# A change to a kernel

A Trainium2 kernel in raw Bass. Each change is traced through the code before it is run; then its result is given, and at the end why.

## The inputs

From the reference program:

~~~python
D_MODEL = 1024
BATCH = 1
SEQ = 256
DEPTH = 2
N_MEM = 256
N_MIXERS = 2
D_MIX = D_MODEL
XA_HEADS = 4
XA_HEAD_DIM = D_MODEL // 16
D_XA = XA_HEADS * XA_HEAD_DIM
D_TOK = D_MIX - D_XA
CONV_WIDTH = 3
ML_HEADS = 4
ML_HEAD_DIM = D_TOK // ML_HEADS
ML_CHUNK = 64
QK_CONV_WIDTH = 4
D_FF = 256 * int(math.ceil(8 * D_MODEL / 3 / 256))
LN_EPS = 1e-5
DEEPNORM_ALPHA = (2.0 * DEPTH) ** 0.25
DEEPNORM_BETA = (8.0 * DEPTH) ** -0.25
N_CONV_LAYERS = (DEPTH + 1) // 2
N_MLSTM_LAYERS = DEPTH // 2
D_IN_CONV = 3 * D_TOK + D_XA
D_IN_MLSTM = 4 * D_TOK + 2 * ML_HEADS + D_XA
DEPTH_2 = 1
CHUNK = 64
MAX_STREAM_CHUNKS = 64
POOL_WINDOWS = (2, 4, 8, 16)
POOL_GROUPS = len(POOL_WINDOWS)
D_POOL = D_MODEL // 2
POOL_GW = D_POOL // POOL_GROUPS
D_CONV = D_MODEL // 2
CONV_WIDTH_2 = 31
N_HEADS = 8
QK_NOPE = 64
QK_ROPE = 32
V_HEAD = 64
Q_LORA = 384
KV_LORA = 256
ROPE_THETA = 10000.0
Q_BLOCK = 128
N_BRANCH = 3
OFF_CONV = D_POOL
OFF_Q = OFF_CONV + 2 * D_CONV
N_EXPERTS = 16
def setup_inputs(seed=0):
    out = dict(first_inputs(seed))
    for name, value in second_inputs(seed + 1).items():
        if name != "x":
            out[name + "_2"] = value
    return out
def setup_inputs(seed=0):
    import zlib
    import numpy as np
    out = dict(_drawn_inputs(seed))
    spreads = {}
    factors = {'head_norm_g': 4.162,
     'b_gate_2': 2.727,
     'conv_b_2': 3.393,
     'conv_ln_g_2': 3.398,
     'conv_ln_b_2': 8.0,
     'q_norm_g_2': 8.0,
     'kv_norm_g_2': 4.369,
     'ln2_b_2': 2.796,
     'pool_scale_2': 5.841}
    for name, (base, spread) in spreads.items():
        noise = np.random.default_rng([zlib.crc32(name.encode()), seed]).standard_normal(out[name].shape)
        drawn = base * np.exp(spread * noise) if base else spread * noise
        out[name] = jnp.asarray(drawn.astype(out[name].dtype))
    for name, factor in factors.items():
        out[name] = (out[name] * factor).astype(out[name].dtype)
    return out
~~~

## The kernel

This version passes the check below. Parts that the changes do not touch are left out, as marked.

~~~python
import collections
import math
from contextlib import ExitStack
import numpy as np
import concourse.bass as bass
from concourse import mybir
from concourse.alu_op_type import AluOpType as ALU
D = 1024
T = 256
FF = 2816
NEXP = 16
NG = 4
# ... lines 13 to 17 left out
TILE = 2048
# ... lines 19 to 22 left out
    def ffn(gate, up, down, gi, ui, di, chunks, up0, late=None):
# ... lines 24 to 33 left out
    def rows(name, idx, blocks, n0, n1, step=2):
# ... lines 35 to 88 left out
    return tiles
def tile_width(t):
# ... lines 91 to 97 stand in the diff
    POFF[_n] = (_o, _o + _w)
    _o += _w
# ... lines 100 to 104 left out
FIXED = 4
RANKED = NEXP - FIXED
# ... lines 107 to 111 left out
KIND = (2, 0, 0, 0, 1, 2)
ROOM = 4 * [32] + [96] + 6 * [64] + 5 * [32]
# ... lines 114 to 120 stand in the diff
    return (v, n, j) == (0, JOBS - 1, 5)
def job_columns(n):
    return sorted({q for _, _, q in PIECES[n]})
# ... lines 124 to 137 left out
def expert_tiles(gated):
    order = []
# ... lines 140 to 156 left out
        self.sem, self.step, self.value, self.after, self.dry = sem, step, 0, {}, True
    def up(self, *events):
        self.value += self.step
        for event in events:
            self.after[event] = self.value
        return self.sem, self.step
    def at(self, *event):
        return self.sem, self.after.get(event, self.step) if self.dry else self.after[event]
# ... lines 165 to 167 left out
        self.after[event] = self.value
# ... lines 169 to 174 left out
    def wait_ge(self, sem, value):
        if self.met.get(id(sem), 0) < value:
            self.e.wait_ge(sem, value)
            self.met[id(sem)] = value
# ... lines 179 to 192 left out
    def tile(self, look=LOOK):
        self.upto(self.taken + look)
        self.taken += 1
# ... lines 196 to 212 left out
def blocks(ap, n):
    return ap.rearrange("p (b n) -> p b n", n=n)
# ... lines 215 to 217 left out
def part_cuts(t):
    kb = t[3] - t[2]
# ... lines 220 to 223 left out
    def __init__(self, ar, at=0):
        self.ar, self.at = ar, at
    def take(self, n):
        self.at += n
        assert self.at <= AR, self.at
        return self.ar[:, self.at - n:self.at]
def program(nc, A, out):
    f32, f32r, i32 = mybir.dt.float32, mybir.dt.float32r, mybir.dt.int32
    ACT = mybir.ActivationFunctionType
    X = mybir.AxisListType.X
    ctx = ExitStack()
    with ctx:
# ... lines 236 to 248 left out
        xe = nc.alloc_sbuf_tensor_at("xe", [128, 2, 8, T], f32, offset=xs_at)
# ... lines 250 to 252 left out
        hf = sb("hf", [128, 2, 2, T])
        hs_at = -(-nc.sbuf_base // 32) * 32
        hhi = sb("hhi", [128, 2, 2, T], f32r)
        hlo = sb("hlo", [128, 2, 2, T], f32r)
        hs = nc.alloc_sbuf_tensor_at("hs", [128, TILE], f32, offset=hs_at)
# ... lines 258 to 265 stand in the diff
        ve = sb("ve", [128, 2])
        rstd = sb("rstd", [128, 2])
# ... lines 268 to 275 left out
        def P(name, a=0, b=None):
            lo, hi = POFF[name]
            return par[:, lo + a:(hi if b is None else lo + b)]
        ident = P("ident")
        gbv = gb[:, :, :].rearrange("p a d -> p (a d)")
        pe, act, dve, pool = [Signal(sem(n)) for n in ("s_pe", "s_act", "s_dve", "s_pool")]
# ... lines 282 to 287 left out
        slot_in = [Signal(sem(f"s_slot{i}"), 16) for i in range(WSLOTS + len(ONCE))]
        late_in = [[Signal(sem(f"s_late{k}{i}"), 16) for i in range(4)] for k in range(2)]
        par_in, brow_in, pos_in, x_in, mem_in, p_in, gb_in, gbin_in, hn_in, out_in = [
# ... lines 291 to 294 left out
        router_in = Signal(sem("s_router"), 16)
# ... lines 296 to 303 left out
        prior = [i - NR if i >= NR else None for i in range(main_tiles)]
        out2_0 = next(i for i, t in enumerate(tiles) if t[0] == "w_out_2")
        etiles = [expert_tiles(v == 0) for v in range(PASSES)]
# ... lines 307 to 314 left out
        place = {}
# ... lines 316 to 334 left out
        arena = Arena(ar)
# ... lines 336 to 341 left out
        arena = Arena(ar)
# ... lines 343 to 364 left out
        arena = Arena(ar)
# ... lines 366 to 393 left out
        S = [up_wsum[:, 0:384], up_wsum[:, 384:768], tmp.rearrange("p s n -> p (s n)")[:, 0:384]]
# ... lines 395 to 398 left out
        sq = zc[:, :, 0:256]
        pTr = kT[:, 0, :, :]
        def held(i):
            return [hold[h * NS + i % NS][:, :] for h in range(2)]
# ... lines 403 to 408 stand in the diff
        wslots += [held(out2_0 + 2)[1], *held(out2_0 + 3), raw[slot[out2_0 + 1]][:, :], *held(m_ple)]
# ... lines 410 to 416 stand in the diff
        earlier = arena.take(128)
        allone = arena.take(128)
# ... lines 419 to 421 left out
        wr = blocks(arena.take(128), NEXP)
        rv = arena.take(32 * 6).rearrange("p (s t n) -> p s t n", s=6, t=2)
        aff, sel_r, s3, s4, oh2, desc = [rv[:, i, :, :] for i in range(6)]
        oh1 = arena.take(32).rearrange("p (t n) -> p t n", t=2)
        gk = arena.take(8).rearrange("p (t g) -> p t g", t=2)
        by_expert = arena.take(6 * 16).rearrange("p (s n) -> p s n", n=16)
        by_column = arena.take(6 * 16).rearrange("p (s n) -> p s n", n=16)
# ... lines 429 to 440 stand in the diff
        flag = arena.take(4)
# ... lines 442 to 449 left out
        tok_hi, tok_lo = [z[:, :, :].rearrange("p b n -> p (b n)").rearrange("p (t d) -> p t d", t=2) for z in (mhi, mlo)]
# ... lines 451 to 465 left out
        def tensor(e):
# ... lines 467 to 469 left out
            def mm(o, l, rr, start, stop):
                return e.matmul(o, l, rr, start=start, stop=stop)
            def tr(o, i, n):
                return e.transpose(o, i, ident[0:n, 0:n])
            class Tile:
# ... lines 475 to 483 left out
                def used(self):
                    return ("tile", self.i)
            def claim(b, *key):
                if b in holder:
                    need.wait_ge(*emptied(holder[b]))
                holder[b] = key
                place[key] = bank_t[b]
                return bank_t[b]
            def bank(*key):
                st["bank"] += 1
                return claim((st["bank"] - 1) % 4, *key)
# ... lines 495 to 511 left out
            def pair(key, w, hi, lo, wait, m=128):
# ... lines 513 to 515 left out
                ins.then_inc(*pe.up(("bank", key), w.used()))
            def parted(key, w, wait):
                for j in range(2):
# ... lines 519 to 528 left out
                    ins.then_inc(*pe.up(("bank", (*key, j)), *([w.used()] if j else [])))
            def parted_early(key, w, wait):
# ... lines 531 to 542 left out
                for j in range(2):
                    ins[j].then_inc(*pe.up(("bank", (*key, j)), *([w.used()] if j else [])))
# ... lines 545 to 629 left out
            def turn_x(n, t, q):
                b = bank("turn", n, t, q)
                need.wait_ge(*dve.at("x", n, t, q))
                for k in range(4):
                    kb = 4 * q + k
                    ins = tr(b[:, 128 * k:128 * k + 128], x[:, t, 128 * kb:128 * kb + 128], 128)
                ins.then_inc(*pe.up(("bank", ("turn", n, t, q)), ("turned", n, t)))
            def turned(n, t):
                for q in range(2):
                    turn_x(n, t, q)
# ... lines 640 to 819 left out
            for i, wdt in ((0, 512), (1, 256)):
                w = Tile("w_uq_2", 512 * i)
                for t in range(2):
                    rows_of(w, t, mhi[:, 4:7, :], mlo[:, 4:7, :], 0, [(y[2 * t + i][:, 0:wdt], 0, wdt)], True, True,
                            lambda k: need.wait_ge(*dve.at("latT", 1, 1)), [[("uq", i), w.used()]] if t else ())
# ... lines 825 to 828 left out
            for t in range(2):
                rows_of(w, t, hhi[:, 0, :, :], hlo[:, 0, :, :], 0, [(y[2 * t + i][:, :], 512 * i, 512 * i + 512) for i in range(2)], True, True,
                        lambda k: need.wait_ge(*dve.at("latT", 1, 1)), [[("y", "ukv", t, 0)], [("y", "ukv", t, 1)] + ([w.used()] if t else [])])
            gate = {"n": 0}
            def gate_half():
# ... lines 834 to 839 left out
                ins.then_inc(*pe.up(("bank", ("gate", n, j, f)), *([w.used()] if f else [])))
            def project(name, hi, lo, wait, banks):
                for j in range(2):
# ... lines 843 to 846 left out
                    ins.then_inc(*pe.up(("projected", name, j), w.used()))
# ... lines 848 to 868 left out
            def turn_p(h):
# ... lines 870 to 873 left out
                ins.then_inc(*pe.up(("bank", ("pT", h))))
            def values(h):
# ... lines 876 to 881 left out
                need.wait_ge(*act.at("pT", h))
# ... lines 883 to 897 left out
            ins.then_inc(*pe.up(("bank", ("mean",))))
# ... lines 899 to 901 left out
            need.wait_ge(*act.at("sq"))
# ... lines 903 to 909 left out
            mm(b[:, 0:256], ones, dg, True, True).then_inc(*pe.up(("bank", ("rstd",))))
            assert gate["n"] == 24
            project("mla_proj_2", mhi[:, 0:4, :], mlo[:, 0:4, :], lambda k: need.wait_ge(*dve.at("headsT", 1)),
                    [claim(4 + j, "y", "mla", j) for j in range(4)])
            project("conv_proj_2", mhi[:, 4:8, :], mlo[:, 4:8, :], lambda k: need.wait_ge(*dve.at("convT")),
# ... lines 915 to 929 stand in the diff
                b = place["pleg", c]
                i = enumber[0]["gate", 0, c]
                need.wait_ge(*slot_in[i_slot(0, i)].at("we", 0, i))
                w = blocks(wslots[i_slot(0, i)], T)
# ... lines 934 to 955 stand in the diff
                need.wait_ge(*pool.at("earlier"))
                mm(b[:, 0:16], earlier, oh1[:, 0, :], True, True)
                mm(b[:, 16:32], earlier, oh1[:, 1, :], True, False)
                mm(b[:, 16:32], allone, oh1[:, 0, :], False, True)
                mm(b[:, 32:48], allone, oh1[:, 0, :], True, False)
                mm(b[:, 32:48], allone, oh1[:, 1, :], False, True).then_inc(*pe.up(("bank", ("places",))))
            def spread():
                b = bank("placesT")
                need.wait_ge(*dve.at("columns"))
# ... lines 965 to 972 stand in the diff
                def weights_in(n, q, j, width=D):
                    i = enumber[v][n, q, j]
                    need.wait_ge(*slot_in[i_slot(v, i)].at("we", v, i))
# ... lines 976 to 985 stand in the diff
                            for z, src in enumerate((tok_hi, tok_lo)):
# ... lines 987 to 999 left out
                def up(n, j):
                    if j == 0:
                        claim(4 + 2 * (n % 2), "egate", v, n)
                        claim(5 + 2 * (n % 2), "eup", v, n)
                    out = [place["egate", v, n], place["eup", v, n]]
                    c0 = group_at(n)
                    ws = [(p0, p1, weights_in(n, q, j)) for p0, p1, q in PIECES[n]]
                    need.wait_ge(*s.act.at("gx", v, group_of(n), j))
                    for k in (2 * j, 2 * j + 1):
                        for z in range(2):
                            for p0, p1, w in ws:
                                ins = mm(out[z][p0:p1, :], xes[group_of(n) % 2][:, k, c0 + p0:c0 + p1], w[:, k % 2, 512 * z:512 * z + 512], k == 0, k == 7)
                    ins.then_inc(*s.pe.up(("used", v, n, j), *([("up", v, n)] if j == 3 else [])))
# ... lines 1013 to 1025 left out
                def down(n, i):
# ... lines 1027 to 1035 left out
                    ins.then_inc(*s.pe.up(("bank", ("ey", v, n, i)), ("used", v, n, j)))
# ... lines 1037 to 1115 left out
        def scalar(e):
            need = Need(e)
            def took(key):
                return ("empty", key)
# ... lines 1120 to 1134 left out
            def from_bank(key, o, i, *events, **k):
                need.wait_ge(*pe.at("bank", key))
                copy(o, i(place[key]), **k).then_inc(*act.up(took(key), *events))
# ... lines 1138 to 1182 left out
            def turned(n, t, qs=(0, 1)):
                for q in qs:
                    need.wait_ge(*pe.at("bank", ("turn", n, t, q)))
                    if n == 7:
                        need.wait_ge(*wlo_made.at(out2_0 + 2, len(part_cuts(tiles[out2_0 + 2])) - 2))
                        copy(xT7[:, 4 * q:4 * q + 4, 128 * t:128 * t + 128],
                             blocks(place["turn", n, t, q][:, :], 128)).then_inc(*act.up(took(("turn", n, t, q)), ("xT7", t, q)))
                        continue
                    copy(xhi[:, 4 * q:4 * q + 4, 128 * t:128 * t + 128],
                         blocks(place["turn", n, t, q][:, :], 128)).then_inc(*act.up(("xhi", n, q, t)))
# ... lines 1193 to 1398 left out
            def latents_turned():
                for n, blks in enumerate(LATENT_BANKS):
                    need.wait_ge(*pe.at("bank", ("latentT", n)))
                    for f, (i, k) in enumerate(blks):
                        copy(mhi[:, 4 + k, :] if i == 0 else hhi[:, 0, k, :], place["latentT", n][:, 256 * f:256 * f + 256],
                             scale=P(("q_g", "kv_g")[i], k, k + 1)).then_inc(*act.up(("lathi", i, k)))
# ... lines 1405 to 1420 left out
            for t in range(2):
# ... lines 1422 to 1427 left out
                copy(kf[:, t, :, 64:96], kr[:, t, :].unsqueeze(1).to_broadcast([128, 8, 32])).then_inc(*act.up(("kf", t)))
            gate = {"n": 0}
            def gate_half():
# ... lines 1431 to 1436 left out
                e.activation(gate_t[n][j][:, 256 * f:256 * f + 256], place["gate", n, j, f][:, 0:256], ACT.Identity if n else ACT.Sigmoid,
                             bias=P("b_gate", blk, blk + 1)).then_inc(*act.up(("gate", n, j), took(("gate", n, j, f))))
            def gate_sigmoid(n, j):
                o = gate_t[n][j]
                need.wait_ge(*act.at("gate", n, j))
                e.activation(o, o, ACT.Sigmoid).then_inc(*act.up(("gates", n, j)))
            for n in range(8):
                gate_half()
                if n == 1:
                    for i in range(2):
                        need.wait_ge(*pe.at("bank", ("poolw", i)))
                        for g in (2 * i, 2 * i + 1):
                            copy(mhi[:, g, :], place["poolw", i][:, 256 * (g % 2):256 * (g % 2) + 256],
                                 scale=P("pool_scale", g, g + 1)).then_inc(*act.up(("poolhi", i)))
# ... lines 1451 to 1478 left out
            need.wait_ge(*dve.at("centred"))
            e.activation(sq, ca, ACT.Square).then_inc(*act.up(("sq",)))
# ... lines 1481 to 1487 left out
            for k in range(4):
                e.activation(ca[:, k, :], ca[:, k, :], ACT.Silu, bias=P("conv_lb", k, k + 1),
                             scale=P("conv_g", k, k + 1)).then_inc(*act.up(("ca", k)))
# ... lines 1491 to 1500 left out
            e.dma_start(pTr, blocks(A["pT"][:, :], T)).then_inc(*p_in.up(("pT",)))
# ... lines 1502 to 1508 left out
            need.wait_ge(*p_in.at("pT"))
# ... lines 1510 to 1515 stand in the diff
            def embedded(t, n):
                from_bank(("ple", t, n), pp[:, t, 512 * n:512 * n + 512], flat, ("pp", t, n))
            def tokens(t):
                need.wait_ge(*dve.at("x", 7, t, 1))
                copy(tok_hi[:, t, :], x[:, t, :]).then_inc(*act.up(("tokhi", t)))
            def gate_part(c):
                need.wait_ge(*pe.at("bank", ("pleg", c)))
# ... lines 1523 to 1537 stand in the diff
                def gather(G):
                    w_ = 128 * len(group_jobs(G))
# ... lines 1540 to 1555 left out
                def take(n, i):
                    need.wait_ge(*s.pe.at("bank", ("ey", v, n, i)))
                    if n:
                        need.wait_ge(*s.pe.at("back", v, n - 1, i, 1))
                    copy(y_hi[:, 512 * i:512 * i + 512], place["ey", v, n, i][:, :]).then_inc(*s.act.up(("yhi", v, n, i)))
# ... lines 1561 to 1604 left out
        def vector(e):
            need = Need(e)
            def took(key):
                return ("empty", key)
# ... lines 1609 to 1621 left out
            def rest(lo, src, hi, event, scale=None):
                need.wait_ge(*act.at(*event))
                if scale is None:
                    return e.tensor_tensor(lo, src, hi.bitcast(f32), ALU.subtract)
                return e.scalar_tensor_tensor(out=lo, in0=src, scalar=scale, in1=hi.bitcast(f32), op0=ALU.mult, op1=ALU.subtract)
            def then(ins, *events):
                ins.then_inc(*dve.up(*events))
                need.wait_ge(*dve.now())
# ... lines 1630 to 1660 left out
                        then(e.tensor_tensor(corr[j], corr[j], place["up", f, c, j][:, 0:256], ALU.add), took(("up", f, c, j)))
# ... lines 1662 to 1673 left out
            def add(n, t, h, tag, half):
                y = place["y", tag, 2 * t + h]
                need.wait_ge(*pe.at("y", tag, t, h))
                alpha = ALPHA1 if n < 6 else ALPHA2
                e.scalar_tensor_tensor(out=half_of(r7 if n == 7 else r, t, h), in0=half_of(x, t, h), scalar=2 * alpha if half else alpha, in1=y[:, :],
                                       op0=ALU.mult, op1=ALU.add,
                                       accum_out=rsum[:, t, h:h + 1]).then_inc(*dve.up(("r", n, t, h), took(("y", tag, 2 * t + h))))
            def mean(n, t):
                need.wait_ge(*dve.at("r", n, t, 1))
                e.tensor_scalar(nmu[:, t:t + 1], rsum[:, t, 0:1], rsum[:, t, 1:2], -1.0 / D, ALU.add,
                                ALU.mult).then_inc(*dve.up(("nmu", n, t)))
            def sums(n, t, tag, half):
                add(n, t, 0, tag, half)
                add(n, t, 1, tag, half)
                mean(n, t)
            def centre(n, t, gbt, loaded):
                need.wait_ge(*loaded)
                need.wait_ge(*dve.at("nmu", n, t))
                e.scalar_tensor_tensor(out=x[:, t, :], in0=(r7 if n == 7 else r)[:, t, :], scalar=nmu[:, t:t + 1], in1=gbt[:, 0:D], op0=ALU.add,
                                       op1=ALU.mult).then_inc(*dve.up(("centred", n, t)))
            def variance(n, t):
                eps = 4 * LN_EPS if n in TWICE else LN_EPS
                need.wait_ge(*act.at("sq", n, t))
                e.tensor_scalar(ve[:, t:t + 1], dev[:, t:t + 1], 1.0 / D, eps, ALU.mult, ALU.add).then_inc(*dve.up(("ve", n, t)))
            def scaled(n, t, gbt, dst=x):
                need.wait_ge(*dve.at("centred", n, t))
                need.wait_ge(*pool.at("rstd", n, t))
                for h in range(2):
                    sums_too = {} if dst is x else {"accum_out": rsum[:, t, h:h + 1]}
                    e.scalar_tensor_tensor(out=half_of(dst, t, h), in0=half_of(x, t, h), scalar=rstd[:, t:t + 1],
                                           in1=gbt[:, D + 512 * h:D + 512 * h + 512], op0=ALU.mult, op1=ALU.add,
                                           **sums_too).then_inc(*dve.up(("x", n, t, h), ("r", n + 0.5, t, h)))
            def turned(n, t, qs=(0, 1)):
                for q in qs if n != 7 else ():
                    rest(xlo[:, 4 * q:4 * q + 4, 128 * t:128 * t + 128], blocks(place["turn", n, t, q][:, :], 128),
                         xhi[:, 4 * q:4 * q + 4, 128 * t:128 * t + 128],
                         ("xhi", n, q, t)).then_inc(*dve.up(("xT", n, q, t), took(("turn", n, t, q))))
            def layer_norm(n, tag, half, loaded, fill=(), opening=False):
# ... lines 1712 to 1750 left out
                    ins = e.tensor_scalar(ang[:, t, :], P("invf"), posf[:, t:t + 1], None, ALU.mult)
# ... lines 1752 to 1822 left out
                        ins = e.tensor_scalar(gs[:, i, :], b[32 * i:32 * i + 4, 0:256], P("b_gates", 0, 1)[32 * i:32 * i + 4], None,
                                              ALU.add)
# ... lines 1825 to 1893 left out
            layer_norm(1, ("ffn", 0), True, gb_in.at("gb", 0), [lambda: w.tile(1), lambda: w.tile(1)])
# ... lines 1895 to 1898 left out
            layer_norm(3, ("ffn", 1), True, gb_in.at("gb", 2), [lambda: w.tile(1)], opening=True)
            ffn(2, True)
            layer_norm(4, ("ffn", 2), True, gb_in.at("gb", 3), [lambda: w.tile(1)])
# ... lines 1902 to 2012 left out
            for n in range(8):
                gate_half()
                if n == 1:
                    for g in range(4):
                        rest(mlo[:, g, :], place["poolw", g // 2][:, 256 * (g % 2):256 * (g % 2) + 256], mhi[:, g, :], ("poolhi", g // 2),
                             P("pool_scale", g, g + 1)).then_inc(*dve.up(("poolT", g), *([took(("poolw", g // 2))] if g % 2 else [])))
# ... lines 2019 to 2026 left out
            def scores(h):
                i = h % 3
                need.wait_ge(*pe.at("bank", ("scores", h)))
                need.wait_ge(*pe.at("bank", ("pT", h - 3) if h > 2 else ("poolw", 1)))
# ... lines 2031 to 2047 left out
            need.wait_ge(*pe.at("bank", ("mean",)))
            e.tensor_tensor(ca, ca, place["mean",][:, 0:256].unsqueeze(1).to_broadcast([128, 4, 256]),
                            ALU.subtract).then_inc(*dve.up(("centred",), took(("mean",))))
# ... lines 2051 to 2062 left out
            need.wait_ge(*pe.at("bank", ("rstd",)))
            need.wait_ge(*dve.at("centred"))
            e.tensor_tensor(ca, ca, place["rstd",][:, 0:256].unsqueeze(1).to_broadcast([128, 4, 256]),
                            ALU.mult).then_inc(*dve.up(("normed",), took(("rstd",))))
            rest(mlo[:, 4:8, :], ca, mhi[:, 4:8, :], ("convhi",)).then_inc(*dve.up(("convT",)))
# ... lines 2068 to 2073 left out
            for i in range(2):
# ... lines 2075 to 2081 left out
                for j in (2 * i, 2 * i + 1):
                    rest(mlo[:, 2 * j:2 * j + 2, :], mgb[:, 2 * j:2 * j + 2, :], mhi[:, 2 * j:2 * j + 2, :],
# ... lines 2084 to 2093 stand in the diff
                then(e.tensor_reduce(m_, src, X, ALU.max))
                then(e.tensor_tensor(oh, src, m_.unsqueeze(2).to_broadcast([128, 2, n]), ALU.is_equal))
                need.wait_ge(*pool.at("desc"))
                then(e.tensor_tensor(oh, oh, dd, ALU.mult))
# ... lines 2098 to 2104 stand in the diff
                e.tensor_tensor(pr[:, :, 0:3], sg4[:, :, 0:3], sg4[:, :, 1:4], ALU.add)
                e.tensor_tensor(pr[:, :, 3:5], sg4[:, :, 0:2], sg4[:, :, 2:4], ALU.add)
                then(e.tensor_tensor(pr[:, :, 5:6], sg4[:, :, 0:1], sg4[:, :, 3:4], ALU.add))
                then(e.tensor_reduce(gsc.rearrange("p t g -> p (t g)"), pr, X, ALU.max))
# ... lines 2109 to 2126 left out
            def placing(first_jobs):
                b = place["places",]
                need.wait_ge(*pe.at("bank", ("places",)))
                posm = by_expert[:, 0:2, :]
                then(e.scalar_tensor_tensor(out=posm, in0=blocks(b[:, 0:32], 16), scalar=1e4, in1=oh1, op0=ALU.add, op1=ALU.mult))
                e.tensor_copy(by_expert[:, 4, :], b[:, 32:48])
                then(e.tensor_scalar(posm, posm, 1e4, None, ALU.subtract))
                need.wait_ge(*pool.at("desc"))
# ... lines 2135 to 2140 stand in the diff
                     took(("places",)))
                square = [128, RANKED, RANKED]
                then(e.tensor_tensor(order, key.unsqueeze(1).to_broadcast(square), key.unsqueeze(2).to_broadcast(square), ALU.is_gt))
                then(e.tensor_reduce(rank, order, X, ALU.add))
                then(e.tensor_tensor(order, rank.unsqueeze(1).to_broadcast(square), slot_row[:, 0:RANKED].unsqueeze(2).to_broadcast(square),
                                     ALU.is_equal))
                for s0, s1, event in ((4, 6, "counted"), (0, 4, "columns")):
# ... lines 2148 to 2153 left out
                    if event == "counted":
# ... lines 2155 to 2158 left out
                        e.tensor_scalar(flag[:, 1:2].bitcast(i32), flag[:, 0:1], 0.5, None, ALU.is_gt).then_inc(*dve.up(("flag",)))
# ... lines 2160 to 2162 left out
            def experts(v, s, part=range(JOBS + 1), amid=None):
# ... lines 2164 to 2197 left out
                def take(n, i):
                    need.wait_ge(*s.act.at("yhi", v, n, i))
                    c0, c1 = 512 * i, 512 * i + 512
                    e.tensor_tensor(y_lo[:, c0:c1], place["ey", v, n, i][:, :], y_hi[:, c0:c1].bitcast(f32),
                                    ALU.subtract).then_inc(*s.dve.up(("ysplit", v, n, i), took(("ey", v, n, i))))
                def add(n, i):
                    if n == JOBS - 1 and v in (0, PASSES - 1):
                        return
                    for t in range(2):
                        need.wait_ge(*s.pe.at("back", v, n, i, t))
                        xa = half_of(x, t, i)
                        if n or v > 1:
                            need.wait_ge(*s.dve.at("added", t, *((v, n - 1) if n else (v - 1, JOBS - 1)), i))
                        elif v:
                            need.wait_ge(*s.dve.at("added", t))
                        else:
                            need.wait_ge(*dve.at("token", t))
                            need.wait_ge(*pe.at("turned", 7, t))
                        if v == 0 and n == max(GATE_AT):
                            need.wait_ge(*dve.at("enriched", t))
                        if n or v:
                            ins = e.tensor_tensor(xa, xa, place["back", v, n, i, t][:, :], ALU.add)
                        else:
                            ins = e.scalar_tensor_tensor(out=xa, in0=xa, scalar=ALPHA2, in1=place["back", v, n, i, t][:, :], op0=ALU.mult, op1=ALU.add)
                        ins.then_inc(*s.dve.up(("added", t), ("added", t, v, n, i), took(("back", v, n, i, t))))
# ... lines 2223 to 2266 left out
                for n in part:
# ... lines 2268 to 2284 left out
                    if n < JOBS:
                        gated(n)
# ... lines 2287 to 2295 stand in the diff
                need.wait_ge(*dve.at("flag"))
                e.reg_load(reg, flag[0:1, 1:2].bitcast(i32))
# ... lines 2298 to 2339 left out
        def gpsimd(e):
            need = Need(e)
            def then(ins, *events):
                ins.then_inc(*pool.up(*events))
                need.wait_ge(*pool.now())
            def rstd_of(n, t):
                need.wait_ge(*dve.at("ve", n, t))
                e.tensor_tensor(rstd[:, t:t + 1], ve[:, t:t + 1], mhalf[:, 0:1], ALU.pow).then_inc(*pool.up(("rstd", n, t)))
# ... lines 2348 to 2364 left out
            e.affine_select(out=sel, in_=sel, compare_op=ALU.not_equal, fill=1.0, base=0, pattern=[[-1, 4], [0, 128]],
                            channel_multiplier=1).then_inc(*pool.up(("sel",)))
# ... lines 2367 to 2370 left out
            def weights(h):
                need.wait_ge(*act.at("decay", h))
                for c in (0, 256):
                    ins = e.affine_select(out=wt[:, h, c:c + 128], in_=wt[:, h, c:c + 128], compare_op=ALU.is_ge, fill=0.0, base=0,
                                          pattern=[[1, 128]], channel_multiplier=-1)
# ... lines 2376 to 2401 left out
            for n in range(16):
# ... lines 2403 to 2414 stand in the diff
            for i, step in enumerate((64, 96, 32)):
# ... lines 2416 to 2425 left out
            then(e.affine_select(out=roomT, in_=roomT, compare_op=ALU.not_equal, fill=96.0, base=-4, pattern=[[0, 1]],
                                 channel_multiplier=1))
            then(e.affine_select(out=roomT, in_=roomT, compare_op=ALU.is_ge, fill=32.0, base=10, pattern=[[0, 1]],
                                 channel_multiplier=-1))
# ... lines 2430 to 2435 stand in the diff
            pool.mark("end")
# ... lines 2437 to 2444 left out
        def sync(e):
# ... lines 2446 to 2454 left out
            def load_expert(v, i, late=None):
                n, q, j = etiles[v][i]
                at, g = i_slot(v, i), eplace[v, i]
                if late is not None:
                    c0, c1 = LATE[late:late + 2]
                    e.dma_start(wslots[at][:, c0:c1], A["we"][bass.ds(rows_of[q] + 128 * j, 128), c0:c1] if q in rows_of else
                                A["we"][0:128, c0:c1]).then_inc(*late_in[late][job_columns(n).index(q)].up(("late", late, q)))
                    return
# ... lines 2463 to 2471 stand in the diff
                    need.wait_ge(*(over if v_ else main).pe.at("used", v_, *[etiles[v_][i_][m] for m in (0, 2)]))
                elif wslot_after[turn_of[g]] is None:
                    need.wait_ge(*pe.at("bank", ("rstd",)))
                elif wslot_after[turn_of[g]][0] == "norm":
                    need.wait_ge(*dve.at("centred", 7, 1))
                    need.wait_ge(*act.at("sq", 7, 1))
# ... lines 2478 to 2494 left out
                if halved(v, n, j):
                    e.dma_start(wslots[at][:, 0:LATE[0]], src[:, 0:LATE[0]]).then_inc(*slot_in[at].up(("we", v, i)))
                else:
                    e.dma_start(wslots[at], src).then_inc(*slot_in[at].up(("we", v, i)))
# ... lines 2499 to 2524 left out
            for i in range(4, len(etiles[0])):
                if i == EARLY_SLOTS:
                    need.wait_ge(*dve.at("merged", 3))
                    e.dma_start(wr, blocks(A["wr"][:, :], NEXP)).then_inc(*router_in.up(("router",)))
                load_expert(0, i)
# ... lines 2530 to 2536 stand in the diff
                s.mark("end")
# ... lines 2538 to 2560 left out
        with nc.Block() as block:
            @block.sync
            def _(e):
                sync(e)
            @block.scalar
            def _(e):
                scalar(e)
            @block.vector
            def _(e):
                vector(e)
            @block.gpsimd
            def _(e):
                gpsimd(e)
            @block.tensor
            def _(e):
                tensor(e)
def feature_major(a):
    a = np.asarray(a)
    n = a.shape[-1] // 128
    a = a.reshape(-1, n, 128).transpose(2, 1, 0)
    return a.reshape(128, -1)
# ... lines 2582 to 2584 left out
def lay_out(inputs):
# ... lines 2586 to 2597 left out
    up = a["exp_w_up_2"][0].reshape(NEXP, 4, 2, 128, D).transpose(0, 1, 3, 2, 4).reshape(NEXP, 4, 128, 2 * D)
# ... lines 2599 to 2601 left out
    def put(name, v):
        lo, hi = POFF[name]
        par[:v.shape[0], lo:hi] = v.reshape(v.shape[0], -1)
# ... lines 2605 to 2611 left out
    put("pool_scale", feature_major(a["pool_scale_2"][0]))
    put("q_g", feature_major(a["q_norm_g_2"][0]))
    put("kv_g", feature_major(a["kv_norm_g_2"][0]))
    put("pool_w", np.ascontiguousarray(a["pool_w_2"][0].transpose(1, 0, 2)))
    put("ident", np.eye(128, dtype=np.float32))
    mask = np.zeros((128, 384), np.float32)
# ... lines 2618 to 2623 stand in the diff
    g = [a["ln_g"][l, j] for l in range(2) for j in range(3)] + [a["ln_in_g_2"], a["ln1_g_2"][0], a["ln2_g_2"][0]]
    b = [a["ln_b"][l, j] for l in range(2) for j in range(3)] + [a["ln_in_b_2"], a["ln1_b_2"][0], a["ln2_b_2"][0]]
    ln = np.stack([np.concatenate([p, q]) for p, q in zip(g, b)])
    rows = np.concatenate([a["b_gates"][0], a["router_bias_2"], a["head_norm_g"][0].reshape(-1)])[None, :]
# ... lines 2628 to 2634 left out
    wr = a["w_router_2"].reshape(8, 128, NEXP).transpose(1, 0, 2).reshape(128, -1)
# ... lines 2636 to 2650 left out
~~~

## The check

Each version is built for the chip and then run in the instruction-level simulator with its race detector on. The run must end, and the outputs must be finite and agree with the reference within bounds. A version can fail by a data race, a semaphore race, a deadlock, NaN or inf, wrong values, a read of memory that it has not written, or a refusal by the build. The simulator fills memory that was never written with NaN and refuses most reads of bytes that still belong to an earlier tile.

## Change 1, to the kernel above

~~~diff
--- before.py
+++ after.py
@@ -91,7 +91,7 @@
     return (t[3] - t[2]) * (t[5] - t[4])
 PARAMS = [("conv_w", 18), ("qkconv", 48), ("conv_dw", 124), ("conv_b", 4), ("conv_g", 4), ("conv_lb", 4),
           ("b_gate", 24), ("pool_scale", 4), ("q_g", 3), ("kv_g", 2), ("pool_w", 512),
-          ("ident", 128), ("mask", 384), ("invf", 16), ("b_gates", 1)]
+          ("ident", 128), ("mask", 384), ("invf", 16), ("b_gates", 1), ("ln1_b", 8)]
 POFF = {}
 _o = 0
 for _n, _w in PARAMS:
@@ -114,7 +114,7 @@
 JOBS, PASSES = len(PIECES), 8
 WSLOTS = 15
 LATE = (2 * 512, 3 * 512, 4 * 512)
-ONCE = (0, 1, 15, 16)
+ONCE = (0, 1, 7, 16, 17)
 EARLY_SLOTS = 7
 EROWS = 768
 def halved(v, n, j):
@@ -258,8 +258,10 @@
         gb = sb("gb", [128, 2, D])
         par = sb("par", [128, NPAR])
         brow = sb("brow", [128, 24])
+        kv_at = -(-nc.sbuf_base // 32) * 32
         kT = sb("kT", [128, 2, 2, T])
         vm = sb("vm", [128, 2, 2, T])
+        kv = nc.alloc_sbuf_tensor_at("kv", [128, TILE], f32, offset=kv_at)
         rsum = sb("rsum", [128, 2, 2])
         nmu = sb("nmu", [128, 2])
         dev = sb("dev", [128, 2])
@@ -403,6 +405,7 @@
         m_ple = out2_0 + 4
         pp = blocks(held(out2_0 + 2)[0], D)
         r7 = blocks(raw[slot[out2_0 + 1]][:, :], D)
+        xTc = hf[:, :, :, :].rearrange("p a b n -> p (a b n)").rearrange("p (k n) -> p k n", n=128)
         xT7 = blocks(raw[slot[out2_0 + 2]][:, :], T)
         wslots = [xe[:, 1, :, :].rearrange("p b n -> p (b n)")] + [ar[:, TILE * i:TILE * (i + 1)] for i in range(4)]
         wslots += held(out2_0 + 1) + [raw[slot[i]][:, :] for i in (out2_0 + 3, m_ple)]
@@ -410,7 +413,7 @@
         wslot_after = [None] * 5 + [("tile", out2_0 + 1)] * 2 + [("raw", out2_0 + 3), ("raw", m_ple)]
         wslot_after += [("tile", out2_0 + 2), ("tile", out2_0 + 3), ("tile", out2_0 + 3), ("norm", 7), ("tile", m_ple), ("tile", m_ple)]
         assert len(wslots) == len(wslot_after) == WSLOTS
-        wslots += [xe[:, 0, :, :].rearrange("p b n -> p (b n)"), r[:, :, :].rearrange("p t d -> p (t d)"), gbv, hs[:, :]]
+        wslots += [xe[:, 0, :, :].rearrange("p b n -> p (b n)"), r[:, :, :].rearrange("p t d -> p (t d)"), kv[:, :], gbv, hs[:, :]]
         arena = Arena(ar, 4 * TILE)
         sel16 = vm[:, :, :, :].rearrange("p a b n -> p (a b n)")[0:16].rearrange("p (q n) -> p q n", n=64)
         hTb = kT[:, :, :, :].rearrange("p a b n -> p a (b n)").rearrange("p a (k n) -> p a k n", n=128)
@@ -429,12 +432,16 @@
         wgt = by_expert[:, 2:4, :]
         posq, wgtq = by_column[:, 0:2, :], by_column[:, 2:4, :]
         key, rank = arena.take(RANKED), arena.take(RANKED)
-        order = arena.take(RANKED * RANKED).rearrange("p (r e) -> p r e", e=RANKED)
+        order_ = arena.take(RANKED * RANKED)
+        order = order_.rearrange("p (r e) -> p r e", e=RANKED)
+        wrb = order_[:, 0:128].rearrange("p (k n) -> p k n", n=NEXP)
+        cbw = by_expert[:, 4, :]
         picked_ = hf[:, :, :, :].rearrange("p a b n -> p (a b n)")
         first_row = arena.take(16).bitcast(i32)
         room = arena.take(16)
         roomT = arena.take(1)[0:16]
         excess = arena.take(16)
+        cbias = excess
         posT = arena.take(T)[0:16]
         posvT = arena.take(T)[0:16]
         posv = arena.take(32).rearrange("p (t n) -> p t n", t=2)
@@ -915,15 +922,26 @@
                     [bank("convp", j) for j in range(4)])
             big_rows("out2", "w_out_2", 4, mhi, mlo, lambda j, k: need.wait_ge(*dve.at("merged", j)), tail=True)
             def affinities(t):
-                if t == 0:
-                    claim(4, "router")
-                b = place["router",]
+                b = claim(4 + t, "router", t)
                 need.wait_ge(*router_in.at("router"))
                 for k in range(8):
-                    need.wait_ge(*act.at("xT7", t, k // 4))
-                    ins = mm(b[:, 16 * t:16 * t + 16], xT7[:, k, 128 * t:128 * t + 128], wr[:, k, :], k == 0, k == 7)
-                if t:
-                    ins.then_inc(*pe.up(("bank", ("router",))))
+                    need.wait_ge(*act.at("xTc" if t else "xT7", t, k // 4))
+                    rows_t = xTc[:, k, :] if t else xT7[:, k, 0:128]
+                    ins = mm(b[:, 0:16], rows_t, wr[:, k, :], k == 0, k == 7)
+                ins.then_inc(*pe.up(("bank", ("router", t))))
+            def shift():
+                b = bank("cbias")
+                need.wait_ge(*pool.at("allone"))
+                need.wait_ge(*dve.at("cbw"))
+                mm(b[:, 0:16], allone, cbw, True, True).then_inc(*pe.up(("bank", ("cbias",))))
+            def turn_centred():
+                for q in range(2):
+                    b = bank("turnc", q)
+                    need.wait_ge(*dve.at("centred", 7, 1))
+                    for k in range(4):
+                        kb = 4 * q + k
+                        ins = tr(b[:, 128 * k:128 * k + 128], x[:, 1, 128 * kb:128 * kb + 128], 128)
+                    ins.then_inc(*pe.up(("bank", ("turnc", q))))
             def gate_part(c, t, at=None, step=None):
                 if t == 0:
                     claim((7, 4, 6, 4)[c], "pleg", c)
@@ -934,22 +952,25 @@
                 for k in range(8):
                     if k == at:
                         step()
+                    need.wait_ge(*act.at("xT7", t, k // 4))
                     ins = mm(b[:, 256 * t:256 * t + 256], xT7[:, k, 128 * t:128 * t + 128], w[:, k, :], k == 0, k == 7)
                 if t:
                     ins.then_inc(*pe.up(("bank", ("pleg", c)), ("used", 0, "gate", c)))
+            shift()
             turned(7, 0)
             w = Tile("ple_proj_2")
             def embedded(t, n):
                 b = bank("ple", t, n)
                 rows_of(w, t, hhi[:, 0, :, :], hlo[:, 0, :, :], 0, [(b[:, :], 512 * n, 512 * n + 512)], True, True,
                         lambda k: need.wait_ge(*dve.at("pT")), [[("bank", ("ple", t, n))] + ([w.used()] if t and n else [])])
+            affinities(0)
+            turn_centred()
+            affinities(1)
             embedded(0, 0)
             embedded(0, 1)
-            affinities(0)
-            turned(7, 1)
-            affinities(1)
             embedded(1, 0)
             embedded(1, 1)
+            turned(7, 1)
             def placing():
                 b = bank("places")
                 need.wait_ge(*dve.at("chosen"))
@@ -965,8 +986,8 @@
                 for t in range(2):
                     ins = tr(b[0:16, 128 * t:128 * t + 128], posq[:, t, :], 128)
                 ins.then_inc(*pe.up(("bank", ("placesT",))))
-            gate_part(0, 0)
-            gate_part(0, 1, 2, placing)
+            gate_part(0, 0, 2, placing)
+            gate_part(0, 1)
             def experts(v, s):
                 def job(n):
                     return JOBS * v + n
@@ -976,10 +997,10 @@
                     return blocks(wslots[i_slot(v, i)], width)
                 def gather(G, parts=range(4)):
                     need.wait_ge(*s.dve.at("pick", v, G))
-                    for t in range(2):
-                        need.wait_ge(*dve.at("token", t))
                     w_ = 128 * len(group_jobs(G))
                     for q in parts:
+                        for t in range(2):
+                            need.wait_ge(*dve.at("token", t, q // 2))
                         b = bank("gather", v, G, q)
                         for k in range(2):
                             c = 128 * (2 * q + k)
@@ -1510,6 +1531,7 @@
             copy(hhi[:, 0, :, :], pTr).then_inc(*act.up(("pThi",)))
             w.rows(4, tail=True)
             square(7, 0)
+            from_bank(("cbias",), cbias, lambda b: b[:, 0:16], ("cbias",))
             turned(7, 0)
             square(7, 1)
             w.tile(1)
@@ -1523,15 +1545,22 @@
                 if c:
                     need.wait_ge(*dve.at("opened", c - 1))
                 e.activation(pg, blocks(place["pleg", c][:, :], T), ACT.Sigmoid).then_inc(*act.up(took(("pleg", c)), ("pg", c)))
+            def turn_centred():
+                need.wait_ge(*act.at("sq", 7, 1))
+                for q in range(2):
+                    from_bank(("turnc", q), xTc[:, 4 * q:4 * q + 4, :], lambda b: blocks(b[:, :], 128), ("xTc", 1, q))
+            turn_centred()
+            need.wait_ge(*pe.at("bank", ("router", 0)))
+            e.activation(aff[:, 0, :], place["router", 0][:, 0:16], ACT.Sigmoid).then_inc(*act.up(("aff", 0), took(("router", 0))))
+            tokens(0)
+            need.wait_ge(*dve.at("logits"))
+            e.activation(aff[:, 1, :], aff[:, 1, :], ACT.Sigmoid).then_inc(*act.up(("aff", 1)))
             embedded(0, 0)
-            tokens(0)
+            tokens(1)
             embedded(0, 1)
-            turned(7, 1)
-            need.wait_ge(*pe.at("bank", ("router",)))
-            e.activation(aff, blocks(place["router",][:, 0:32], 16), ACT.Sigmoid).then_inc(*act.up(("aff",), took(("router",))))
             embedded(1, 0)
             embedded(1, 1)
-            tokens(1)
+            turned(7, 1)
             normed(7)
             gate_part(0)
             def experts(v, s):
@@ -2084,10 +2113,35 @@
                          ("mergedhi", j)).then_inc(*dve.up(("merged", j)))
             rest(hlo[:, 0, :, :], pTr, hhi[:, 0, :, :], ("pThi",)).then_inc(*dve.up(("pT",)))
             w.rows(4, tail=True)
-            layer_norm(7, "out2", False, gb_in.at("gb", 6), [lambda: w.tile(1)])
-            def tokens(*ts):
-                for t in ts:
-                    rest(tok_lo[:, t, :], x[:, t, :], tok_hi[:, t, :], ("tokhi", t)).then_inc(*dve.up(("token", t)))
+            def shift():
+                need.wait_ge(*router_in.at("router"))
+                then(e.tensor_tensor(wrb, wr, P("ln1_b").unsqueeze(2).to_broadcast([128, 8, NEXP]), ALU.mult))
+                e.tensor_reduce(cbw, wrb.rearrange("p k n -> p n k"), X, ALU.add).then_inc(*dve.up(("cbw",)))
+            def logits():
+                need.wait_ge(*act.at("cbias"))
+                need.wait_ge(*pool.at("rstd", 7, 1))
+                need.wait_ge(*pe.at("bank", ("router", 1)))
+                e.scalar_tensor_tensor(out=aff[:, 1, :], in0=place["router", 1][:, 0:16], scalar=rstd[:, 1:2], in1=cbias, op0=ALU.mult,
+                                       op1=ALU.add).then_inc(*dve.up(("logits",), took(("router", 1))))
+            sums(7, 0, "out2", False)
+            centre(7, 0, gbv, gb_in.at("gb", 6))
+            variance(7, 0)
+            shift()
+            scaled(7, 0, gbv)
+            add(7, 1, 0, "out2", False)
+            add(7, 1, 1, "out2", False)
+            mean(7, 1)
+            centre(7, 1, gbv, gb_in.at("gb", 6))
+            variance(7, 1)
+            for q in range(2):
+                need.wait_ge(*pe.at("bank", ("turnc", q)))
+            scaled(7, 1, gbv)
+            w.tile(1)
+            logits()
+            def tokens(h):
+                for t in range(2):
+                    c = slice(512 * h, 512 * h + 512)
+                    rest(tok_lo[:, t, c], x[:, t, c], tok_hi[:, t, c], ("tokhi", t)).then_inc(*dve.up(("token", t, h), ("token", t)))
             def first_max(oh, src, n, *events):
                 m_ = small[:, 0:2]
                 dd = desc[:, :, 0:n]
@@ -2098,7 +2152,8 @@
                 then(e.tensor_reduce(m_, oh, X, ALU.max))
                 then(e.tensor_tensor(oh, dd, m_.unsqueeze(2).to_broadcast([128, 2, n]), ALU.is_equal), *events)
             def route():
-                need.wait_ge(*act.at("aff"))
+                for t in range(2):
+                    need.wait_ge(*act.at("aff", t))
                 need.wait_ge(*brow_in.at("brow"))
                 then(e.tensor_tensor(sel_r, aff, brow[:, 8:24].unsqueeze(1).to_broadcast([128, 2, 16]), ALU.add))
                 sg4 = sel_r.rearrange("p t (g n) -> p (t g) n", n=4)
@@ -2135,6 +2190,7 @@
                 need.wait_ge(*pool.at("slot"))
                 then(e.tensor_copy(by_column[:, 0:2, 0:FIXED], by_expert[:, 0:2, RANKED:NEXP]), ("fixed",))
                 first_jobs()
+                tokens(1)
                 shares()
                 e.tensor_copy(by_column[:, 2:6, 0:FIXED], by_expert[:, 2:6, RANKED:NEXP]).then_inc(*dve.up(("kept",)))
                 then(e.scalar_tensor_tensor(out=key, in0=b[:, 32:32 + RANKED], scalar=16.0, in1=desc[:, 0, 0:RANKED], op0=ALU.mult, op1=ALU.add),
@@ -2287,9 +2343,8 @@
                     if n == max(GATE_AT):
                         enriched()
             first_jobs = lambda: experts(0, main, None)
+            route()
             tokens(0)
-            route()
-            tokens(1)
             placing(first_jobs)
             reg = e.alloc_register("flag_dve")
             def load_flag():
@@ -2403,12 +2458,12 @@
                 e.memset(by_expert[:, 5, n:n + 1], float(EROWS * n))
                 ins = e.memset(desc[:, :, n:n + 1], 16.0 - n)
             ins.then_inc(*pool.up(("desc",)))
+            e.memset(allone, 1.0).then_inc(*pool.up(("allone",)))
             for t in range(2):
                 rstd_of(7, t)
             then(e.memset(earlier, 1.0))
-            then(e.affine_select(out=earlier, in_=earlier, compare_op=ALU.is_gt, fill=0.0, base=0, pattern=[[1, 128]],
-                                 channel_multiplier=-1))
-            e.memset(allone, 1.0).then_inc(*pool.up(("earlier",)))
+            e.affine_select(out=earlier, in_=earlier, compare_op=ALU.is_gt, fill=0.0, base=0, pattern=[[1, 128]],
+                            channel_multiplier=-1).then_inc(*pool.up(("earlier",)))
             e.iota(slot_i[:, 0:128], [[1, 128]], base=0, channel_multiplier=0)
             then(e.iota(slot_i[:, 128:129], [[0, 1]], base=0, channel_multiplier=1))
             e.tensor_copy(slot_row, slot_i[:, 0:128])
@@ -2430,6 +2485,7 @@
             then(e.affine_select(out=roomT, in_=roomT, compare_op=ALU.is_ge, fill=32.0, base=-4, pattern=[[0, 1]],
                                  channel_multiplier=1))
             pool.mark("roomT")
+            need.wait_ge(*pe.at("used", 0, *[etiles[0][ONCE[2]][m] for m in (0, 2)]))
             then(e.memset(sel16, 0.0))
             e.affine_select(out=sel16, in_=sel16, compare_op=ALU.not_equal, fill=1.0, base=0, pattern=[[-1, 16], [0, 64]],
                             channel_multiplier=1).then_inc(*pool.up(("sel16",)))
@@ -2463,9 +2519,11 @@
                 if g in ONCE[0:2]:
                     need.wait_ge(*pe.at("bank", ("rstd",)))
                 elif g == ONCE[2]:
+                    need.wait_ge(*dve.at("pT"))
+                elif g == ONCE[3]:
                     for t in range(2):
                         need.wait_ge(*dve.at("x", 7, t, 1))
-                elif g == ONCE[3]:
+                elif g == ONCE[4]:
                     need.wait_ge(*pe.at("tile", m_ple))
                 elif turn_of[g] >= WSLOTS:
                     v_, i_ = esequence[ring[turn_of[g] - WSLOTS]]
@@ -2530,7 +2588,7 @@
             for late in range(2):
                 for i in range(len(etiles[0]) - len(job_columns(JOBS - 1)), len(etiles[0])):
                     load_expert(0, i, late)
-            n, _, j = etiles[0][ONCE[2]]
+            n, _, j = etiles[0][ONCE[3]]
             need.wait_ge(*pe.at("used", 0, n, j))
             e.dma_start(gbv, A["ln"][8:9, :].broadcast_to((128, 2 * D))).then_inc(*last_in.up(("gb", 8)))
             for s in (*raw_in, *slot_in):
@@ -2618,6 +2676,7 @@
     mask[0:64, 64:128] = -1e30
     mask[0:64, 128 + 192:384] = -1e30
     put("mask", mask)
+    put("ln1_b", feature_major(a["ln1_b_2"][0]))
     put("b_gates", gate_columns(a["b_gates"][0][None, :])[0])
     invf = np.power(np.float32(10000.0), -np.arange(0, 32, 2, dtype=np.float32) / np.float32(32))
     put("invf", np.tile(invf.astype(np.float32), (128, 1)))
~~~

### Trace

1. Hunks in order.
 - PARAMS gains `("ln1_b", 8)`, so par grows 32 B.
 - ONCE becomes `(0, 1, 7, 16, 17)`.
 - `kv` overlays kT and vm as a weight slot. `xTc` views hf. wslots gains `kv[:, :]`.
 - `wrb` lies in `order_`, `cbw` in by_expert row 4, `cbias` in excess.
 - PE: router rows go to banks 4 and 5. `shift`, `turn_centred`, a new sequence, and `placing` inside `gate_part(0, 0)`. Gather waits on token halves.
 - ACT: copies cbias and xTc, does the sigmoid in two parts, reorders.
 - DVE: layer_norm 7 unrolled, with `shift`, `logits` and tokens by halves.
 - Pool: allone earlier, and a wait before sel16.
 - Sync: a wait for the kv slot, indices moved. lay_out fills `ln1_b`.

2. Algebra. `centre` writes x = (r7+nmu)*g, and `scaled` gives x*rstd + b. Logits for t=1 are therefore rstd·(x_centred·wr) + b·wr. `wrb = wr * ln1_b` in [128,8,16], and the reduce over k gives cbw [128,16]. `mm(b[:, 0:16], allone, cbw, True, True)` sums the partitions into every row. `feature_major` puts feature 128k+p at [p,k], as wr has it. The bias is that of `ln1_b_2`, row 7 of the stacked norms. Which row the event `("gb", 6)` loads is left out; the norm after out2 is ln1. The numbers agree up to fp32 rounding.

3. Space and overlay. kT is 2·2·256·4 = 4096 B, vm likewise, and kv is 2048·4 = 8192 B from a start rounded to 32. hs is built the same way over hhi and hlo, which have that size too. wrb takes 128 of order_'s 12·12 = 144. xTc needs 8·128 = 1024, as hf has.

4. Does the kv load overwrite pTr while it is read? pTr lies in kT. Readers are ACT `copy(hhi[:, 0, :, :], pTr)` and DVE `rest(hlo[:, 0, :, :], pTr, ...)`, which waits for pThi and raises pT. Sync waits `dve.at("pT")` for g == ONCE[2], so both are done. Index 7 is EARLY_SLOTS, and wr's wait on merged 3 comes before pT on DVE. No cycle is added there.

5. Is kv overwritten while it still holds weights? sel16 lies in vm: Pool now waits for `used` of etile 7 before its memset. hTb lies in kT and has no new wait. ROOM starts 4*[32], so the four fixed columns fill job 0's 128 rows, and `ws` holds one weight per piece. Job 0 then has up to 16 up tiles, and index 7 would fall among them (the order itself is left out). An h buffer follows the last up of its job, which follows that use. Under that reading hTb is ordered. Could the Pool wait deadlock? Its tile is consumed in up(0), which needs gx of group 0, made from the fixed columns in `first_jobs`. Where sel16 is consumed is left out; posT, with which it pairs, comes only after `columns`. No printed line closes a cycle.

6. Slot indices. The appended order is xe0, r, kv, gbv, hs, against 0, 1, 7, 16, 17. ONCE[3] waits for x 7 (the gb readers finished) and ONCE[4] for `("tile", m_ple)`. The reload of gbv uses `etiles[0][ONCE[3]]`. One entry was inserted before 15 and 16, so the later ones shift by one, in agreement.

7. PE banks. convp leaves the counter at 0 mod 4 from its own start; call the next bank a. cbias a, turn(7,0) a+1 and a+2, turnc a+3 and a, ple a+1, a+2, a+3, a, turn(7,1) a+1 and a+2, places a+3. turnc 1 in a waits for the cbias copy, which ACT makes before turned(7,0). ple(0,0) waits for the ACT copy of turn(7,0), and turn(7,1) for the ple copies, which ACT makes before its own turned(7,1). Router 0 in bank 4 and router 1 in bank 5 claim the emptied y banks; took is raised by ACT for 0 and by DVE for 1.

8. Cross-engine cycle? ACT waits for logits before embedded(0,0). Logits need cbias (ACT earlier), rstd (Pool), router 1 (PE), and come after DVE's w.tile(1). Router 1 needs xTc, which ACT copies before that wait. ACT's w.tile(1) is before turn_centred. PE embedded comes after affinities(1). No cycle among the printed lines.

9. WAR on x: PE transposes x[:,1] after `centred`. DVE's scaled waits `pe.at("bank", ("turnc", q))` for both q before overwriting, and its rstd wait covers ACT's square through ve. tok_hi over mhi: ACT's tokens(0) now comes after turn_centred, whose PE event is behind all of out2's matmuls; the TensorE page of the Trainium skill says MATMULs complete in program order. So mhi has no readers left.

10. aff: ACT writes row 0, DVE row 1, ACT takes its sigmoid in place after `logits`, and route waits for both. cbw row 4 is overwritten in placing only after bank places, later on PE. xTc in hf is overwritten by picks only after router 1. cbias lies in excess, whose later writer is left out; route already waits for aff 1, behind the logits read. allone is written before rstd's waits, after desc, in the same arena; shift waits for its event. `logits` has one PSUM input, one SBUF scalar and one SBUF tensor input, legal on VectorE.

11. Token halves: tokens(0) writes columns 0:512 for both t, tokens(1) the rest after first_jobs. Gather part q reads 256q to 256q+255, so q//2 is the right half. `("token", t)` ends at the later half, which add waits for. tokens(0) needs tokhi 1, after embedded(0,0) on ACT; that chain needs no DVE event later than logits. gate_part now waits for xT7 by t and k//4, and ACT makes both halves before pleg.

12. Weighing: the riskiest new access is the kv load over kT and vm, closed by the pT wait at its start and by Pool's `used` wait for sel16; hTb rests on the order of job 0. Left-out lines (hTb's writer, sel16's consumer) keep some doubt, but no printed line shows a fault. The forecast is a pass.

Verdict before the run: it passes the check (chance of passing: 72 in 100).

### Result

The version passed the check. It also gave the right result on a Trainium2 chip.

## Why change 1 passed

A near version failed with a data race:

~~~text
RaceCondition: Single-core race (core 0)
READ(raw3) without proper synchronization with prior op WRITE(raw3) which is Activation instruction #1074, but this READ is only synchronized with Activation instructions through #1072.
Prior Instruction I-7668 : ACT Activation wait:S[s_pe]>=461 out=[dt.float32@raw3_set+128:[[2048, 128], [256, 4], [1, 128]]] in=[dt.float32@psw3_set:[[512, 128], [1, 512]], 0, 1, 0] func=ActivationFunctionType.Copy  update:S[s_act]++1
[cut]
~~~

From that version to this one:

~~~diff
--- before.py
+++ after.py
@@ -953,4 +953,5 @@
                     if k == at:
                         step()
+                    need.wait_ge(*act.at("xT7", t, k // 4))
                     ins = mm(b[:, 256 * t:256 * t + 256], xT7[:, k, 128 * t:128 * t + 128], w[:, k, :], k == 0, k == 7)
                 if t:
~~~

The order of work decides it. Before the change, `affinities(0)` and `affinities(1)` each waited on `act.at("xT7", t, k // 4)` for its own token block. `gate_part`, later on the same engine, inherited that order without a wait of its own. The change points the second block at `"xTc"` and moves `turned(7, 1)` behind `embedded(1, 1)`. On ACT the copies into `xT7` for t=1 become the last before `normed(7)`. The added `need.wait_ge(*act.at("xT7", t, k // 4))` in `gate_part` restores the order.

The near version lacks only that line. Its message names an ACT Copy into raw3 at offset +128, with 4 blocks of stride 256 and 128 columns: the t=1, q=0 half of `xT7`. The reader, likely the matmul of `gate_part(0, 1)`, is ordered only through ACT #1072. On ACT `embedded(1, 0)`, `embedded(1, 1)` and the copy, #1074, follow one another. So #1072 is likely the `embedded(1, 0)` copy, which PE meets when `placing` claims its bank.

The rule comes from the message and the code; the Trainium skill's overview also says that unsynchronised engines on the same memory are a real hazard.

The trace in hindsight. The forecast was right. Step 11 decided it, with "gate_part now waits for xT7 by t and k//4", in one clause; step 12 ranked the kv load above it, which the near run does not support as the riskiest access. Step 5 rested on left-out lines for the order of etiles, the h buffer and the consumer of sel16; step 2 on an unseen load of `("gb", 6)`; step 10 on the unseen later writer of excess. The pass settles the simulator side of these doubts, and the correct chip output agrees with it.

To carry over. When a change points an earlier reader at another buffer and moves the producing copies later, check whether a later reader on the same engine had relied on the earlier reader's wait, and find its own wait for each part that it reads.
